# A change to a kernel

A Trainium2 kernel in raw Bass. Each change is traced through the code before it is run; then its result is given, and at the end why.

## The inputs

From the reference program:

~~~python
D_MODEL = 1024
BATCH = 1
SEQ = 256
DEPTH = 2
GRID_W = 64
CTX_LEN = 256
HEAD_DIM = 64
AXIS_DIM = HEAD_DIM // 2
ROPE_THETA = 10000.0
EPS = 1e-6
Q_BLOCK = 128
N_MOD = 6
GLA_HEADS = 4
GLA_DK = 64
GLA_DV = 128
GLA_GATE_RANK = 16
GLA_GATE_NORM = 16.0
GLA_CHUNK = 64
ATT_HEADS = 8
ATT_KV_HEADS = 2
SWA_HEADS = 16
SWA_KV_HEADS = 2
SWA_WINDOW = 128
MOE_GROUPS = 4
MOE_EXPERTS_PER_GROUP = 4
MOE_TOPK = 2
D_EXPERT = 256
EVEN_WIDTHS = (GLA_HEADS * GLA_DK, GLA_HEADS * GLA_DK, GLA_HEADS * GLA_DV, GLA_HEADS * GLA_DV,
               2 * GLA_GATE_RANK, ATT_HEADS * HEAD_DIM, ATT_KV_HEADS * HEAD_DIM, ATT_KV_HEADS * HEAD_DIM)
EVEN_IN = sum(EVEN_WIDTHS)
EVEN_MIX = GLA_HEADS * GLA_DV + ATT_HEADS * HEAD_DIM
ODD_Q = SWA_HEADS * HEAD_DIM
ODD_KV = SWA_KV_HEADS * HEAD_DIM
ODD_IN = ODD_Q + 2 * ODD_KV
ODD_MIX = ODD_Q
N_EVEN = (DEPTH + 1) // 2
N_ODD = DEPTH // 2
DEPTH_2 = 4
N_MIXERS = 4
RMS_EPS = 1e-6
NEG_INF = -1e30
TINY = 1e-30
A_HEADS = D_MODEL // HEAD_DIM
def setup_inputs(seed=0):
    out = dict(first_inputs(seed))
    for name, value in second_inputs(seed + 1).items():
        if name != "x":
            out[name + "_2"] = value
    return out
def setup_inputs(seed=0):
    import zlib
    import numpy as np
    out = dict(_drawn_inputs(seed))
    spreads = {}
    factors = {'norm_mix': 2.797,
     'gla_gate_b': 2.914,
     'gla_out_norm': 5.802,
     'att_q_norm': 8.0,
     'att_k_norm': 8.0,
     'swa_sink': 8.0,
     'swa_q_norm': 8.0,
     'swa_k_norm': 8.0,
     'router_group_b': 55.698,
     'router_expert_b': 18.489,
     'a_cmp_pos_k_2': 14.43,
     'b_sub_gain_2': 29.808,
     'norm_ffn': 3.551,
     'norm_post_2': 4.157}
    for name, (base, spread) in spreads.items():
        noise = np.random.default_rng([zlib.crc32(name.encode()), seed]).standard_normal(out[name].shape)
        drawn = base * np.exp(spread * noise) if base else spread * noise
        out[name] = jnp.asarray(drawn.astype(out[name].dtype))
    for name, factor in factors.items():
        out[name] = (out[name] * factor).astype(out[name].dtype)
    return out
~~~

## The kernel

This version passes the check below. Parts that the changes do not touch are left out, as marked.

~~~python
from contextlib import ExitStack
import numpy as np
import concourse.bass as bass
from concourse import mybir
F32 = mybir.dt.float32
F32R = mybir.dt.float32r
U32 = mybir.dt.uint32
ACT = mybir.ActivationFunctionType
ALU = mybir.AluOpType
AX = mybir.AxisListType
P = 128
S = 256
D = 1024
KT = D // P
LAT, CTX = 0, 1
NT = 2 * S // P
LT = S // P
HALF = 4 * 512
SLOTS = 3
NEG = -1e30
EPS = 1e-6
TINY = 1e-30
HD = 64
# ... lines 24 to 37 left out
GATE_AT = {2: 2560, 3: 3072, 4: 2560, 5: 3072}
# ... lines 39 to 56 left out
C_PATTERNS = ((128, 1), (512, 4), (2048, 16))
def alibi(n):
    return [float(np.float32(2.0 ** (-8.0 * (i + 1) / n))) for i in range(n)]
def fields(table):
    at, out = 0, {}
    for name, width in table:
        out[name] = (at, at + width)
        at += width
    return out, at
SMALL, N_SMALL = fields([
    ("cond", KT * 2), ("mod_b", 2 * 48), ("norm_mix", 2 * KT), ("norm_ffn", 2 * KT), ("norm_pre", 4 * KT),
    ("gate_b", 4), ("att_q", HD), ("att_k", HD), ("swa_q", HD), ("swa_k", HD), ("gla_norm", GLA_DV),
    ("sub_gain", 2 * HD), ("router_b", 2 * 20), ("sink", 16), ("lam", 4 * HD), ("pos_k", 16), ("pos_v", 16),
    ("router_w", 2 * KT * 20), ("lr_w", KT * 32), ("gl_w", KT * 48), ("gate_w", 2 * 256),
    ("w2_k", 2 * 128), ("w2_v", 2 * 64)])
CONST, N_CONST = fields([("ident", P), ("causal", LT * S), ("rope", LT * 64), ("pick", 2),
                         ("gla_masks", 2 * 7 * P)])
# ... lines 74 to 80 stand in the diff
     ("in1", 5), ("out1", 4), ("experts1", 3 * NE), ("in2", 2 * IN_BLOCKS[2]), ("compress", 4), ("out2", 4)]
    + [(f"{kind}{i}", 2 * n) for i in (3, 4, 5) for kind, n in (("in", IN_BLOCKS[i]), ("out", 2))])
AFTER_TILES = 3 * NE - len(RING_CHUNKS)
def const_arrays():
    p = np.arange(P)
    t = np.arange(S).reshape(LT, P)
    k = np.arange(S)
    dist = t[:, :, None] - k[None, None, :]
    causal = np.where(dist >= 0, -dist, NEG)
    inv = (np.float32(10000.0) ** (-np.arange(0, 32, 2, dtype=np.float32) / np.float32(32))).astype(np.float32)
    row, col = (np.arange(S) // 64).astype(np.float32), (np.arange(S) % 64).astype(np.float32)
# ... lines 92 to 94 left out
    for n, m in enumerate(LEVELS[1:]):
# ... lines 96 to 99 left out
    band[:, :, :S] = np.where(np.abs(dist) <= 128, 0.0, NEG)
# ... lines 101 to 103 left out
    cmp_bias = np.where(cd[:, :, None, :] >= 0, -sl[None, None, :, None] * cd[:, :, None, :], NEG)
    dil = np.stack([np.where((dist >= 0) & (dist <= w) & (dist % d == 0), -dist, NEG) for w, d in C_PATTERNS])
    def pack(a):
        return np.moveaxis(a, -2, 0).reshape(P, -1).astype(np.float32)
    pick = (p[:, None] % 32 == np.arange(2)[None, :]).astype(np.float32)
    const = np.concatenate([np.eye(P), pack(causal), pack(rope), pick, pack(masks)], 1)
    before = (p[:, None] < p[None, :]).astype(np.float32)
    e = np.arange(NE)
    def row(v):
        return np.broadcast_to(v, (P, len(v)))
    late = np.concatenate([pack(band), np.moveaxis(cmp_bias, 1, 0).reshape(P, -1),
# ... lines 115 to 121 stand in the diff
def chunks_of(w):
    r = by_rows(w)
    out = []
# ... lines 125 to 130 left out
def gates_first(i, w):
    return np.concatenate([w[:, GATE_AT[i]:GATE_AT[i] + D], w[:, 0:GATE_AT[i]]], 1)
# ... lines 133 to 145 left out
def host_layout(a):
# ... lines 147 to 177 left out
    for at in range(0, P, 32):
# ... lines 179 to 197 left out
    const, late, dilated = const_arrays()
# ... lines 199 to 203 left out
class Banks:
    def __init__(self, banks, full, free):
        self.banks, self.full, self.free = banks, full, free
        self.fills = self.drains = 0
    def take(self, pe):
        n = self.fills
        if n >= len(self.banks):
            pe.wait_ge(self.free, n - len(self.banks) + 1)
        self.fills += 1
        return self.banks[n % len(self.banks)]
    def drained(self, pe, fills=None):
        fills = self.fills if fills is None else fills
        if fills:
            pe.wait_ge(self.free, fills)
    def filled_bank(self, eng):
        self.drains += 1
        eng.wait_ge(self.full, self.drains)
        return self.banks[(self.drains - 1) % len(self.banks)]
# ... lines 222 to 224 left out
    def next(self, semaphore, n=1):
        self.count[semaphore.name] = self.count.get(semaphore.name, 0) + n
        self.eng.wait_ge(semaphore, self.count[semaphore.name])
def early_half(i, u, n_u):
    n, rest = divmod(u - n_u // (4 if i == 0 else 8), max(1, n_u // 12))
    return n if rest == 0 and 0 <= n < 2 * SLOTS else None
def build_program(nc, d_x, d_ctx, d_w, d_small, d_post, d_const, d_late, d_dilated, d_out, layers=6):
    with ExitStack() as stack:
        def sb(name, *shape):
            return stack.enter_context(nc.sbuf_tensor(name, [P, *shape], F32))
        def sem(name):
            return stack.enter_context(nc.semaphore(name))
# ... lines 237 to 240 left out
        bank = [stack.enter_context(nc.psum_tensor(f"bank{i}", [P, 512], F32)) for i in range(8)]
        with ExitStack() as zone:
            x, ring, hT_flat, Z, mix, arena = (zone.enter_context(t) for t in shared(F32))
        x_r, ring_low, hT_r, Z_r, mix_r, arena_r = (stack.enter_context(t) for t in shared(F32R))
        ring_high = stack.enter_context(nc.sbuf_tensor("ring_high", [P, SLOTS, HALF], F32R))
        rows = sb("rows", 2 * D)
# ... lines 247 to 259 left out
        earlier = stack.enter_context(nc.sbuf_tensor("earlier", [P, P], mybir.dt.bfloat16))
# ... lines 261 to 265 left out
        hT_spare = hT_flat[:, KT * S:]
# ... lines 267 to 283 left out
            lo, hi = LATE[name]
            return phase[:, lo:hi]
        band = late("band").rearrange("p (t k) -> p t k", t=LT)
# ... lines 287 to 293 stand in the diff
        slot_full = [sem(f"slot_full{s}") for s in range(SLOTS)]
        high_ready = sem("high_ready")
        low_ready = sem("low_ready")
# ... lines 297 to 302 left out
        s_full, s_free = sem("s_full"), sem("s_free")
        v_full, v_free = sem("v_full"), sem("v_free")
# ... lines 305 to 324 left out
        z_act_ready = sem("z_act_ready")
# ... lines 326 to 329 left out
        max_ready = sem("max_ready")
        probs_ready = sem("probs_ready")
        maps_ready = sem("maps_ready")
        probs_mixed = sem("probs_mixed")
        soft_in, soft_out = sem("soft_in"), sem("soft_out")
# ... lines 335 to 340 stand in the diff
        u_full, u_free = sem("u_full"), sem("u_free")
        d_full, d_free = sem("d_full"), sem("d_free")
        dve_step = sem("dve_step")
# ... lines 344 to 358 left out
        y_weighed = sem("y_weighed")
        A = Banks(bank[0:4], a_full, a_free)
        SC = Banks(bank[4:6], s_full, s_free)
# ... lines 362 to 367 stand in the diff
        whole = {}
        split_drains = []
        tenancy = []
        moe_at = {}
        zs = {0: Z[:, :].rearrange("p (t n) -> p t n", t=NT),
# ... lines 373 to 379 left out
        zo = {4: zs[0][:, :, D:2 * D], 2: Z[:, 0:2 * D].rearrange("p (t n) -> p t n", t=2)}
        def ar(lo, n):
            return arena[:, lo:lo + n]
        mod_bank, mod_turn_bank = bank[4], bank[5]
# ... lines 384 to 432 left out
        s_ring = [ar(4096 + 768 * b, 768) for b in range(2)] + [scratch[:, 0:768]]
        p_ring = [ar(5632 + 768 * b, 768) for b in range(3)]
        pT_ring = [hT_spare[:, 512 * b:512 * b + 512] for b in range(3)]
# ... lines 436 to 475 left out
        def _(act):
# ... lines 477 to 484 left out
            def mod_copy(rows, n=1):
                for _ in range(min(n, MOD_STEPS - mod_copies[0])):
                    mod_copies[0] += 1
                    act.wait_ge(mod_full, mod_copies[0])
                    nc.scalar.activation(rows, mod_bank[:, :].rearrange("p (j n) -> p j n", j=4), ACT.Copy).then_inc(mod_copied, 1)
# ... lines 490 to 500 left out
            def chunk_high(n, full=None, halves=(0, 1)):
                slot = n % SLOTS
                act.wait_ge(slot_full[slot], 16 * (n // SLOTS + 1) if full is None else full)
                for h in halves:
                    half = slice(h * HALF // 2, (h + 1) * HALF // 2)
                    nc.scalar.activation(ring_high[:, slot, half], ring[:, slot, half], ACT.Copy).then_inc(high_ready, 1)
# ... lines 507 to 509 left out
            def out_high(i, u, n_u):
                m = early_half(i, u, n_u)
                if m is not None:
                    chunk_high(STREAM[f"out{i}"][0] + m // 2, halves=(m % 2,))
            def gate_silu(i):
# ... lines 515 to 518 left out
                n.then_inc(z_act_ready, 1)
# ... lines 520 to 522 left out
            def normed(t):
                seen.next(scale_ready)
                nc.scalar.activation(mix[:, t, :], x[:, t, :], ACT.Copy, scale=rstd[:, t:t + 1]).then_inc(normed_ready, 1)
            def features(T, scale_bias=None, split=None):
                per = 4 // T
                hT = hT4 if T == 4 else hT2
                for j in range(KT // per):
                    parts = []
                    for n in range(per):
                        for s in range(T // LT):
                            k = j * per + n
                            scale, bias = scale_bias(k, s) if scale_bias else (1.0, None)
# ... lines 535 to 543 left out
            def projected(blocks, first=None, scale=lambda t: 1.0, after=None, between=None):
                n_chunks = sum(w // 256 for _, _, w in blocks)
                start, made = 0, SLOTS
                for n, (dst, T, w) in enumerate(blocks):
# ... lines 548 to 551 left out
                    for t in range(T):
                        drain((dst(t), lambda b, w=w: b[:, 0:w], scale(t), None))
# ... lines 554 to 564 left out
            def q_features(dst, n_ft, T, scale):
                per = 4 // T
                for j in range(n_ft // per):
                    drain((dst[:, j * per * T * P:(j + 1) * per * T * P], lambda b: b[:, :], scale, None))
# ... lines 569 to 581 left out
            def pT_out(u, width):
                drain((pT_ring[u % 3][:, 0:width], lambda b, w=width: b[:, 0:w], 1.0, None))
            def pT_pair_out(u, width):
                b = PT.filled_bank(act)
                nc.scalar.activation(pT_ring[u % 3][:, 0:width], b[:, 0:width], ACT.Copy).then_inc(pt_free, 1)
# ... lines 587 to 591 left out
            def sparse_experts():
# ... lines 593 to 624 left out
                for t in range(NT):
                    act.wait_ge(y_back[t], 32)
                    nc.scalar.activation(gathered[:, t, 0, :], gathered[:, t, 0, :], ACT.Copy,
                                         scale=tile_weight[:, t:t + 1]).then_inc(y_weighed, 1)
# ... lines 629 to 741 left out
            def gla():
                for dst, scale in ((qT, QSCALE), (kT, 1.0)):
                    for f in range(2):
                        drain((dst[:, f, :], lambda b: b[:, :], scale, None))
# ... lines 746 to 748 left out
                nc.scalar.activation(X[1], X[1], ACT.Exp).then_inc(gate_soft, 1)
# ... lines 750 to 752 left out
                for n in range(len(LEVELS) + 1):
                    seen.next(expo_in)
                    nc.scalar.activation(X[n % 2], X[n % 2], ACT.Exp, scale=1.0 / GLA_GATE_NORM).then_inc(expo_out, 1)
# ... lines 756 to 768 left out
                i.then_inc(z_act_ready, 1)
            def attention_heads(i):
                if i == 0:
# ... lines 772 to 774 left out
                    for s in range(2):
                        keys = 512 if s == 0 else 256
                        n_u = LT * 8
                        for u in range(n_u + 2):
# ... lines 779 to 781 left out
                            if u < n_u:
                                seen.next(max_ready)
                                exp_probs(u, bank[2 + u % 4][:, 0:keys], p_ring[u % 3][:, 0:keys], s * 16 + u).then_inc(probs_ready, 1)
# ... lines 785 to 788 left out
                else:
# ... lines 790 to 793 left out
                    for u in range(n_u + 2):
# ... lines 795 to 797 left out
                        if u < n_u:
                            seen.next(max_ready)
                            exp_probs(u, bank[2 + u % 4][:, :], p_ring[u % 3][:, 0:512], u, scale=head_rstd[:, root_of(u):root_of(u) + 1])
                            nc.scalar.activation(esink[:, u:u + 1], sm("sink")[:, u % 16:u % 16 + 1], ACT.Exp,
                                                 bias=nmax[:, u:u + 1]).then_inc(probs_ready, 1)
# ... lines 803 to 805 left out
            def second_layer(i):
# ... lines 807 to 825 left out
                if i == 2:
                    drain((scratch[:, 0:S], lambda b: b[:, 0:S], 1.0, None))
                    drain(*[(zs[2][:, t, 3584:3632], lambda b, t=t: b[:, t * 48:(t + 1) * 48], rstd[:, t:t + 1], None)
# ... lines 829 to 841 left out
            def sparse():
# ... lines 843 to 851 left out
                nc.scalar.activation(gates.rearrange("p (t n) -> p t n", t=LT), zs[2][:, :, 3584:3632], ACT.Exp,
                                     scale=-1.0).then_inc(cmp_out, 1)
                def gelu_exp(src):
                    g = gelu_t[0:60, src * 256:(src + 1) * 256]
                    seen.next(cmp_in)
                    nc.scalar.activation(g, g, ACT.Exp, scale=-1.0).then_inc(cmp_out, 1)
                gelu_exp(0)
                def compressed(u):
# ... lines 860 to 880 left out
                    if u in CMP_SCORE:
                        seen.next(cmp_in)
                        nc.scalar.activation(cmp_s[:, :], cmp_s[:, :], ACT.Exp).then_inc(cmp_out, 1)
# ... lines 884 to 891 left out
                for u in range(n_u + 2):
                    if u < n_u:
# ... lines 894 to 899 left out
                        exp_probs(u, s_ring[u % 3][:, nk:2 * nk], p_ring[u % 3][:, nk:2 * nk], 2 * u + 1).then_inc(probs_ready, 1)
# ... lines 901 to 904 left out
            def differential():
                seen.next(cmp_in)
                nc.scalar.activation(lam[:, 2:4], lam[:, 0:2], ACT.Exp).then_inc(cmp_out, 1)
                n_u = LT * 8
                for u in range(n_u + 3):
                    if u >= 3:
                        pT_out(u - 3, P * ((u - 3) // 8 + 1))
                    if u < n_u:
                        seen.next(max_ready)
                        nk = P * (u // 8 + 1)
                        exp_probs(u, s_ring[u % 3][:, 0:nk], p_ring[u % 3][:, 0:nk], 2 * u)
                        exp_probs(u, s_ring[u % 3][:, nk:2 * nk], p_ring[u % 3][:, nk:2 * nk], 2 * u + 1).then_inc(maps_ready, 1)
                        out_high(3, u, n_u)
            def dilated_heads():
                n_u = LT * 4
                for u in range(n_u + 3):
                    if u >= 3:
                        pT_out(u - 3, P * ((u - 3) // 4 + 1))
                    if u < n_u:
                        seen.next(max_ready)
                        nk = P * (u // 4 + 1)
# ... lines 926 to 949 stand in the diff
            for i in range(2, layers):
                second_layer(i)
        @block.tensor
        def _(pe):
# ... lines 954 to 1006 left out
            def transposes(src, T, half_ready=None):
                per = 4 // T
                for j in range(KT // per):
                    if half_ready and j % (KT // per // 2) == 0:
                        half_ready(j // (KT // per // 2))
                    b = A.take(pe)
                    for n in range(per):
                        for t in range(T):
                            i = nc.tensor.transpose(b[:, (n * T + t) * P:(n * T + t + 1) * P],
                                                    src[:, t, (j * per + n) * P:(j * per + n + 1) * P], ident)
                    i.then_inc(a_full, 1)
            def project(name, T, blocks, between=None):
                hT = split_views(name, T)
                low0 = seen.count.get("act_low", 0)
                for n, (tiles, w) in enumerate(blocks):
                    banks = [A.take(pe) for _ in range(tiles)]
# ... lines 1023 to 1082 left out
            def attend(n_u, score, turn, weigh, lag_events, lead=2, between=None, paired=False, turned=A):
                pT_at = {}
                for step in range(n_u + lead + 1):
# ... lines 1086 to 1091 left out
                    if lead <= step < n_u + lead:
# ... lines 1093 to 1097 left out
                        turn(u, b).then_inc(turned.full, 1)
                        pT_at[u] = turned.fills
                    if step > lead:
                        turned.drained(pe, pT_at[step - lead - 1])
                        weigh(step - lead - 1)
            def turn_blocks(src, n, b):
                for j in range(n):
                    i = nc.tensor.transpose(b[:, j * P:(j + 1) * P], src[:, j * P:(j + 1) * P], ident)
                return i
            def gla():
# ... lines 1108 to 1110 left out
                A.drained(pe)
                seen.next(mod_ready)
                gw = sm("gate_w", "p (d n) -> p d n", d=2)
                for d in range(2):
                    if d == 1:
                        mod_late(MOD_GATES)
                    for f in range(2):
                        b = V.take(pe)
                        nc.tensor.matmul(b[:, :], gw[:, d, f * P:(f + 1) * P], lrT, start=True,
                                         stop=True).then_inc(v_full, 1)
                def pair_products(blocks):
                    banks = [G.take(pe) for _ in range(2)]
# ... lines 1123 to 1151 left out
                G.drained(pe)
# ... lines 1153 to 1161 left out
                A.drained(pe)
# ... lines 1163 to 1186 left out
            def rows_of(h):
                return slice(64 * (h % 2), 64 * (h % 2) + 64)
            def first_attention(i):
                if i == 0:
# ... lines 1191 to 1197 left out
                    for s in range(2):
                        keys = 512 if s == 0 else 256
                        k0 = 0 if s == 0 else S
                        def score(u):
                            banks = [SQ.take(pe) for _ in range(2)]
                            for n in range(2):
                                h, qt = (u + n) % 8, u // 8
                                nc.tensor.matmul(banks[n][:, 0:keys], q4[rows_of(h), h // 2, s * S + qt * P:s * S + (qt + 1) * P],
                                                 k4[rows_of(h), h // 4, k0:512], start=True, stop=True).then_inc(q_full, 1)
                        def weigh(u):
                            h = u % 8
                            if h == 0:
                                out_bank[0] = V.take(pe)
                            for j in range(keys // P):
                                t = k0 // P + j
                                m = nc.tensor.matmul(out_bank[0][:, h * HD:(h + 1) * HD], pT_ring[u % 3][:, j * P:(j + 1) * P],
                                                     z[:, t, 2176 + (h // 4) * HD:2176 + (h // 4 + 1) * HD],
                                                     start=(j == 0), stop=(j == keys // P - 1))
                            if h == 7:
                                m.then_inc(v_full, 1)
                        attend(LT * 8, score, lambda u, b: turn_blocks(p_ring[u % 3], keys // P, b), weigh, probs_ready,
                               between=(lambda u: early_rows(0, NT, u)) if s == 0 else None, paired=True, turned=PT)
                else:
# ... lines 1221 to 1227 left out
                    q8 = aq.rearrange("p (f t) -> p f t", f=8)
                    k4 = ak[:, 0:1024].rearrange("p (v t) -> p v t", v=2)
                    def score(u):
                        banks = [SQ.take(pe) for _ in range(2)]
                        for n in range(2):
                            h, qt = (u + n) % 16, u // 16
                            nc.tensor.matmul(banks[n][:, :], q8[rows_of(h), h // 2, qt * P:(qt + 1) * P], k4[rows_of(h), h // 8, :],
                                             start=True, stop=True).then_inc(q_full, 1)
                    def weigh(u):
                        h = u % 16
                        if h % 8 == 0:
                            out_bank[0] = V.take(pe)
                        for t in range(NT):
                            m = nc.tensor.matmul(out_bank[0][:, (h % 8) * HD:(h % 8 + 1) * HD], pT_ring[u % 3][:, t * P:(t + 1) * P],
                                                 z[:, t, 1152 + (h // 8) * HD:1152 + (h // 8 + 1) * HD],
                                                 start=(t == 0), stop=(t == NT - 1))
                        if h % 8 == 7:
                            m.then_inc(v_full, 1)
                    attend(LT * 16, score, lambda u, b: turn_blocks(p_ring[u % 3], 4, b), weigh, probs_ready,
                           between=lambda u: early_rows(1, LT, u), paired=True, turned=PT)
            out_bank = [None]
            def router(i, T):
                project_narrow(T, sm("router_w", "p (l k n) -> p l k n", l=2, k=KT)[:, i], 20)
                pe.wait_ge(late_loaded, 16)
                A.drained(pe)
                fold(V.take(pe), T, "fold32", 20).then_inc(v_full, 1)
            def ranks(T):
# ... lines 1255 to 1258 left out
                for d in range(1, T):
                    nc.tensor.matmul(b[:, NE * d:NE * T], dense[:, 0:P], picks[:, 0:NE * (T - d)], start=False, stop=(d == T - 1),
                                     skip_group_check=True)
# ... lines 1262 to 1264 left out
                m.then_inc(v_full, 1)
            def sparse_experts():
                A.drained(pe)
                SC.drained(pe)
                V.drained(pe)
# ... lines 1270 to 1330 left out
            def experts(i):
# ... lines 1332 to 1336 left out
                A.drained(pe)
                SC.drained(pe)
                V.drained(pe)
# ... lines 1340 to 1398 left out
            def first_layer(i):
# ... lines 1400 to 1404 left out
                if i == 0:
# ... lines 1406 to 1408 left out
                    A.drained(pe)
                    gla()
                else:
                    project("first", NT, [(NT, 256)] + [(LT, 512)] * 2)
                    A.drained(pe)
# ... lines 1414 to 1416 left out
                V.drained(pe)
# ... lines 1418 to 1421 left out
                A.drained(pe)
# ... lines 1423 to 1430 left out
            def second_layer(i):
                pe.wait_ge(x_ready, 12 + LT * (i - 2))
                transposes(x, LT)
                def between(n):
                    if n == HEADS_AFTER[i]:
                        A.drained(pe, A.fills - LT)
                        n_ft = 6 if i == 4 else 8
                        for at in (0,) if i == 2 else (0, n_ft * P):
                            head_features(lambda t, f: zs[i][:, t, at + f * P:at + (f + 1) * P], n_ft, LT)
                        heads_turned[0] = A.fills
                project("project", LT, [(LT, 512)] * IN_BLOCKS[i], between)
                if i == 2:
                    project_narrow(LT, sm("gl_w", "p (k n) -> p k n", k=KT), 48)
                    A.drained(pe)
                    fold(A.take(pe), LT, "fold64", 48).then_inc(a_full, 1)
                    A.drained(pe)
                else:
# ... lines 1448 to 1454 stand in the diff
            def sparse():
                z = zs[2]
                seen.next(heads_ready)
# ... lines 1458 to 1461 left out
                for src in range(2):
                    b = V.take(pe)
# ... lines 1464 to 1471 left out
                    i.then_inc(v_full, 1)
# ... lines 1473 to 1475 left out
                q8 = aq.rearrange("p (f t) -> p f t", f=8)
                fills = {}
                def compressed(u):
# ... lines 1479 to 1486 left out
                    if u == CMP_KV:
                        A.drained(pe, fills["hidden"])
# ... lines 1489 to 1499 left out
                    if u in CMP_SCORE:
                        qt = CMP_SCORE.index(u)
                        A.drained(pe, fills["kv"])
                        banks = [SC.take(pe) for _ in range(2)]
                        for h in range(16):
# ... lines 1505 to 1507 left out
                            if h >= 14:
                                i.then_inc(s_full, 1)
# ... lines 1510 to 1516 left out
                    if u in CMP_OUT:
                        A.drained(pe, fills["probs"])
# ... lines 1519 to 1525 left out
                k8 = ak.rearrange("p (b v t) -> p b v t", b=2, v=4)
                def score(u):
                    qt = u // 16
                    nk = P * (qt + 1)
                    banks = [SC.take(pe) for _ in range(2)]
                    for br in range(2):
                        for n in range(2):
                            h = (u + n) % 16
                            i = nc.tensor.matmul(banks[n][:, br * nk:(br + 1) * nk], q8[rows_of(h), h // 2, qt * P:(qt + 1) * P],
                                                 k8[rows_of(h), br, h // 4, 0:nk], start=True, stop=True)
                            if br == 1:
                                i.then_inc(s_full, 1)
                def weigh(u):
# ... lines 1539 to 1547 left out
                    if h % 4 == 3:
                        m.then_inc(v_full, 1)
                attend(LT * 16, score, lambda u, b: turn_blocks(p_ring[u % 3], 2 * (u // 16 + 1), b), weigh, probs_ready,
                       between=compressed, paired=True)
            def differential():
                z = zs[3]
                q8 = aq.rearrange("p (f t) -> p f t", f=8)
                k8 = ak.rearrange("p (f t) -> p f t", f=8)
                def score(u):
                    h, qt = u % 8, u // 8
                    nk = P * (qt + 1)
                    for m in range(2):
                        b = SC.take(pe)
                        nc.tensor.matmul(b[:, 0:nk], q8[rows_of(m), h, qt * P:(qt + 1) * P],
                                         k8[rows_of(m), h, 0:nk], start=True, stop=True).then_inc(s_full, 1)
                def weigh(u):
                    h, qt = u % 8, u // 8
                    if h % 4 == 0:
                        out_bank[0] = V.take(pe)
                    for j in range(qt + 1):
                        m = nc.tensor.matmul(out_bank[0][:, (h % 4) * P:(h % 4 + 1) * P], pT_ring[u % 3][:, j * P:(j + 1) * P],
                                             z[:, j, 2048 + h * P:2048 + (h + 1) * P], start=(j == 0), stop=(j == qt))
                    if h % 4 == 3:
                        m.then_inc(v_full, 1)
                attend(LT * 8, score, lambda u, b: turn_blocks(p_ring[u % 3], u // 8 + 1, b), weigh, probs_mixed)
            def dilated_heads():
# ... lines 1574 to 1576 left out
                def score(u):
                    h, qt = u % 4, u // 4
                    nk = P * (qt + 1)
                    for part in ((0, 1), (2,)):
                        b = SC.take(pe)
                        for n, g in enumerate(part):
                            hh = g * 4 + h
                            i = nc.tensor.matmul(b[:, n * nk:(n + 1) * nk], q6[rows_of(hh), hh // 2, qt * P:(qt + 1) * P],
                                                 k6[rows_of(hh), hh // 2, 0:nk], start=True, stop=True)
                        i.then_inc(s_full, 1)
                def weigh(u):
                    h, qt = u % 4, u // 4
                    if h % 2 == 0:
                        out_bank[0] = V.take(pe)
                    for j in range(qt + 1):
                        m = nc.tensor.matmul(out_bank[0][:, (h % 2) * 256:(h % 2 + 1) * 256], pT_ring[u % 3][:, j * P:(j + 1) * P],
                                             z[:, j, 1536 + h * 256:1536 + (h + 1) * 256], start=(j == 0), stop=(j == qt))
                    if h % 2 == 1:
                        m.then_inc(v_full, 1)
                attend(LT * 4, score, lambda u, b: turn_blocks(p_ring[u % 3], u // 4 + 1, b), weigh, probs_mixed)
            def stick():
# ... lines 1598 to 1619 stand in the diff
            seen.next(cond_ready)
            for i in range(min(layers, 2)):
                first_layer(i)
            for i in range(2, layers):
                second_layer(i)
        @block.vector
        def _(dve):
            seen = Seen(dve)
            own = {}
            ve = nc.vector
            def signal(ins, semaphore):
                ins.then_inc(semaphore, 1)
                own[semaphore.name] = own.get(semaphore.name, 0) + 1
                return own[semaphore.name]
            def then(ins, semaphore=dve_step):
                dve.wait_ge(semaphore, signal(ins, semaphore))
            def vbank():
                return V.filled_bank(dve)
            def over(v, n):
                return v.unsqueeze(2).broadcast_to([P, v.shape[1], n])
            def under(v, n):
                return v.unsqueeze(1).broadcast_to([P, n, v.shape[1]])
# ... lines 1642 to 1644 left out
            def chunk_low(n, ready=None, halves=(0, 1)):
                slot = n % SLOTS
                if ready is None:
                    if 0 in halves:
                        splits[0] += 1
                    ready = 2 * splits[0]
                for h in halves:
                    half = slice(h * HALF // 2, (h + 1) * HALF // 2)
                    dve.wait_ge(high_ready, ready + (h - 1))
                    ve.tensor_tensor(ring_low[:, slot, half], ring[:, slot, half], ring_high[:, slot, half],
                                     ALU.subtract).then_inc(low_ready, 1)
# ... lines 1656 to 1658 left out
            def out_low(i, u, n_u):
                m = early_half(i, u - 3, n_u)
                if m is not None:
                    chunk_low(STREAM[f"out{i}"][0] + m // 2, halves=(m % 2,))
# ... lines 1663 to 1760 left out
            def gla():
# ... lines 1762 to 1772 left out
                dve.wait_ge(gate_in, own["gate_in"])
# ... lines 1774 to 1781 left out
                def halves(v, m):
# ... lines 1783 to 1828 left out
                dve.wait_ge(pairs_free, own["pairs_free"])
# ... lines 1830 to 1873 left out
                    def out(u):
                        qt = u // 8
                        b = vbank()
                        at = s * 16 + qt * 8
                        then(ve.reciprocal(rsum[:, 0:8], sums[:, at:at + 8]))
                        signal(ve.tensor_tensor(mix[:, 2 * s + qt, 512:1024].rearrange("p (h d) -> p h d", h=8),
                                                b[:, :].rearrange("p (h d) -> p h d", h=8), over(rsum[:, 0:8], HD), ALU.mult), v_free)
# ... lines 1881 to 1891 left out
            def reuse(u):
                if u >= 3:
                    seen.next(probs_ready)
# ... lines 1895 to 1897 left out
                def out(u):
                    b = vbank()
                    at = u - 7
                    then(ve.tensor_tensor(rsum[:, 0:8], sums[:, at:at + 8], esink[:, at:at + 8], ALU.add))
                    then(ve.reciprocal(rsum[:, 0:8], rsum[:, 0:8]))
                    c = (at % 16) * HD
                    signal(ve.tensor_tensor(mix[:, at // 16, c:c + 512].rearrange("p (h d) -> p h d", h=8),
                                            b[:, :].rearrange("p (h d) -> p h d", h=8), over(rsum[:, 0:8], HD), ALU.mult), v_free)
# ... lines 1906 to 2190 left out
            def second_layer(i):
# ... lines 2192 to 2211 left out
                dve.wait_ge(x_ready, own["x_ready"])
# ... lines 2213 to 2216 left out
            def biased(u, bias, slope, maps, split=False):
                nk = bias.shape[1]
                dst = s_ring[u % 3][:, 0:maps * nk].rearrange("p (m k) -> p m k", m=maps)
                if split:
# ... lines 2221 to 2223 left out
                    dve.wait_ge(s_free, n)
# ... lines 2225 to 2382 left out
            def dilated_heads():
                dve.wait_ge(dilated_loaded, 16)
# ... lines 2385 to 2403 left out
                for u in range(n_u + 5):
# ... lines 2405 to 2408 left out
                    out_low(4, u, n_u)
                    if u >= 5 and (u - 5) % 2 == 1:
                        v, b = u - 5, vbank()
# ... lines 2412 to 2414 left out
                        then(ve.tensor_tensor(mix[:, v // 4, c:c + 512].rearrange("p (h d) -> p h d", h=2),
                                              b[:, :].rearrange("p (h d) -> p h d", h=2), over(r, 256), ALU.mult), v_free)
                        if v == 1:
# ... lines 2418 to 2451 stand in the diff
            dve.wait_ge(small_loaded, 16)
            dve.wait_ge(const_loaded, 16)
            for i in range(min(layers, 2)):
# ... lines 2455 to 2458 left out
        def _(pool):
# ... lines 2460 to 2478 left out
            def add_sums(i):
                T = NT if i == 0 else LT
                pool.wait_ge(a_free, whole["gates2", i])
                for c in range(2 * T):
                    t, half = down_half(c)
                    pool.wait_ge(d_free, (NE - 2) * 2 * T + c + 1)
                    nc.gpsimd.tensor_tensor(mix[:, t, half], mix[:, t, half], gate_rows[:, t // LT, half], ALU.mult).then_inc(sum_gated, 1)
                    seen.next(sum_gated)
                    nc.gpsimd.tensor_tensor(x[:, t, half], x[:, t, half], mix[:, t, half], ALU.add).then_inc(sum_added, 1)
# ... lines 2488 to 2517 left out
                nc.gpsimd.tensor_copy(earlier[:, :], late("before")).then_inc(earlier_ready, 1)
# ... lines 2519 to 2524 left out
            if layers > 1:
                of_tiles(NT)
                for lo, hi in ((0, Q_ROOTS), (Q_ROOTS, Q_ROOTS + 16), (Q_ROOTS + 16, Q_ROOTS + 32)):
                    of_heads(lo, hi, HD)
                of_tiles(LT)
                add_sums(1)
            for i in range(2, layers):
                of_rows(LT, scale_ready)
                if i == 3:
                    for g in range(4):
                        of_heads(4 * g, 4 * g + 4, 2 * HD)
# ... lines 2536 to 2540 left out
                    nc.gpsimd.tensor_scalar(ss[:, t:t + 1], ss_half[:, t, 1:2], 1.0 / D, ss[:, t:t + 1], ALU.mult, ALU.add).then_inc(mean_ready, 1)
                    seen.next(mean_ready)
                    nc.gpsimd.tensor_tensor(rstd[:, t:t + 1], ss[:, t:t + 1], half_neg[:, 0:1], ALU.pow).then_inc(rstd_ready, 1)
# ... lines 2544 to 2550 stand in the diff
            sp.dma_start(small[:, 0:n_early], d_small[:, 0:n_early]).then_inc(small_loaded, 16)
            sp.dma_start(x[:, 0:LT, :], d_x.rearrange("(t p) n -> p t n", p=P)).then_inc(x_loaded, 16)
            sp.dma_start(x[:, LT:NT, :], d_ctx.rearrange("(t p) n -> p t n", p=P)).then_inc(x_loaded, 16)
            n_res = N_CONST - 2 * 7 * P
            sp.dma_start(const[:, :], d_const[:, 0:n_res]).then_inc(const_loaded, 16)
            def load(n):
                if n == STREAM["in0"][0] + SLOTS:
                    sp.dma_start(small[:, n_early:], d_small[:, n_early:]).then_inc(small_loaded, 16)
                if n == STREAM["mod_late"][0]:
                    sp.dma_start(phase[:, 0:2 * 7 * P], d_const[:, n_res:N_CONST]).then_inc(masks_loaded, 16)
                if n == STREAM["out0"][0] + SLOTS:
# ... lines 2562 to 2668 left out
~~~

## The check

Each version is built for the chip and then run in the instruction-level simulator with its race detector on. The run must end, and the outputs must be finite and agree with the reference within bounds. A version can fail by a data race, a semaphore race, a deadlock, NaN or inf, wrong values, a read of memory that it has not written, or a refusal by the build. The simulator fills memory that was never written with NaN and refuses most reads of bytes that still belong to an earlier tile.

## Change 1, to the kernel above

~~~diff
--- before.py
+++ after.py
@@ -74,7 +74,7 @@
 LATE, N_LATE = fields([("band", LT * 512), ("cmp_bias", LT * 16 * CMP_N), ("cmp_valid", LT * CMP_N),
                        ("before", P), ("one", 1), ("e128", NE), ("e15", NE), ("spare", 8), ("fold32", 20), ("fold64", 48)])
 PHASE = max(2 * 7 * P, N_LATE)
-DILATED, N_DILATED = fields([("dilated", 3 * LT * S), ("strict", LT * S)])
+DILATED, N_DILATED = fields([("dilated", 3 * LT * S), ("earlier_keys", P), ("later_sum", P), ("whole_sum", P)])
 STREAM, N_LOADS = fields(
     [("mod_early", 2 * MOD_EARLY), ("in0", 9), ("mod_late", 2 * (MOD_STEPS - MOD_EARLY)), ("out0", 4),
      ("experts0", len(RING_CHUNKS)),
@@ -115,7 +115,8 @@
                            pack((cd >= 0).astype(np.float64)), before, np.ones((P, 1)),
                            row(P * e), row(P * (NE - 1 - e)), row(np.arange(8)),
                            p[:, None] % 32 == np.arange(20), p[:, None] % 64 == np.arange(48)], 1)
-    dilated = np.concatenate([pack(dil), pack(np.where(dist > 0, 0.0, NEG))], 1)
+    dilated = np.concatenate([pack(dil), np.where(p[:, None] < p[None, :], 0.0, NEG), np.where(p[:, None] >= p[None, :], -1.0, 0.0),
+                              np.full((P, P), -1.0)], 1)
     return [np.ascontiguousarray(a, np.float32) for a in (const, late, dilated)]
 def by_rows(w):
     return w.reshape(-1, P, w.shape[1]).transpose(1, 0, 2)
@@ -287,7 +288,7 @@
         cmp_bias = late("cmp_bias").rearrange("p (t n) -> p t n", t=LT)
         cmp_valid = late("cmp_valid").rearrange("p (t n) -> p t n", t=LT)
         dilated = rows[:, 0:3 * LT * S].rearrange("p (g t k) -> p g t k", g=3, t=LT)
-        strict = rows[:, 3 * LT * S:4 * LT * S].rearrange("p (t k) -> p t k", t=LT)
+        earlier_keys, later_sum, whole_sum = (rows[:, DILATED[n][0]:DILATED[n][1]] for n in ("earlier_keys", "later_sum", "whole_sum"))
         gate_rows = rows[:, :].rearrange("p (s n) -> p s n", s=2)
         x_loaded, small_loaded, const_loaded = sem("x_loaded"), sem("small_loaded"), sem("const_loaded")
         late_loaded, dilated_loaded, post_loaded = sem("late_loaded"), sem("dilated_loaded"), sem("post_loaded")
@@ -335,6 +336,8 @@
         cmp_blk, cmp_hid, cmp_probs = sem("cmp_blk"), sem("cmp_hid"), sem("cmp_probs")
         pairs_full, pairs_free = sem("pairs_full"), sem("pairs_free")
         pt_full, pt_free, q_full = sem("pt_full"), sem("pt_free"), sem("q_full")
+        t_full, stick_probs, stick_summed = sem("t_full"), sem("stick_probs"), sem("stick_summed")
+        stick_soft = sem("stick_soft")
         cmp_in, cmp_out = sem("cmp_in"), sem("cmp_out")
         route_in, route_out = sem("route_in"), sem("route_out")
         g_full, g_free = sem("g_full"), sem("g_free")
@@ -362,6 +365,10 @@
         V = Banks(bank[6:8], v_full, v_free)
         PT = Banks(bank[0:2], pt_full, pt_free)
         SQ = Banks(bank[2:6], q_full, probs_ready)
+        ST = Banks(bank[4:6] + bank[0:4], t_full, stick_probs)
+        stick_mag = [arena[:, 4096 + 768 * b:4864 + 768 * b] for b in range(2)]
+        stick_sum = [arena[:, 5632 + 768 * b:6400 + 768 * b] for b in range(2)]
+        stick_p = [hT_spare[:, 768 * b:768 * (b + 1)] for b in range(2)]
         def root_of(u):
             return Q_ROOTS + 16 * (u % 16 // 8) + 8 * (u // 16) + u % 8
         G = Banks(bank[0:4], pairs_full, pairs_free)
@@ -926,24 +933,27 @@
                         exp_probs(u, s_ring[u % 3][:, 0:3 * nk], p_ring[u % 3][:, 0:3 * nk], u).then_inc(maps_ready, 1)
                         out_high(4, u, n_u)
             def stick():
-                n_u = LT * 16
-                for u in range(n_u + 3):
-                    if u >= 3:
-                        pT_out(u - 3, P * ((u - 3) // 16 + 1))
-                    if u < n_u:
-                        nk = P * (u // 16 + 1)
-                        mag = s_ring[u % 3][:, 512:512 + nk]
-                        seen.next(soft_in)
-                        nc.scalar.activation(mag, mag, ACT.Exp).then_inc(soft_out, 1)
+                for s in range(9):
+                    if s < 8:
+                        mag = stick_mag[s % 2]
+                        for n in range(2):
+                            seen.next(soft_in)
+                            b = ST.banks[(2 * s + n) % 6]
+                            nc.scalar.activation(mag[:, 384 * n:384 * (n + 1)], b[:, 0:384], ACT.Abs).then_inc(soft_out, 1)
+                        seen.next(soft_out, 2)
+                        nc.scalar.activation(mag, mag, ACT.Exp, scale=-1.0).then_inc(soft_out, 1)
                         seen.next(soft_out)
                         nc.scalar.activation(mag, mag, ACT.Ln, bias=1.0).then_inc(soft_out, 1)
                         seen.next(soft_out)
-                    if 1 <= u <= n_u:
-                        nk = P * ((u - 1) // 16 + 1)
-                        seen.next(max_ready)
-                        nc.scalar.activation(p_ring[(u - 1) % 3][:, 512:512 + nk], p_ring[(u - 1) % 3][:, 256:256 + nk],
-                                             ACT.Exp).then_inc(probs_ready, 1)
-                        out_high(5, u - 1, n_u)
+                    if s >= 1:
+                        for n in range(2):
+                            u = 2 * (s - 1) + n
+                            seen.next(stick_summed)
+                            nc.scalar.activation(stick_p[(s - 1) % 2][:, 384 * n:384 * (n + 1)], ST.banks[u % 6][:, 0:384],
+                                                 ACT.Exp).then_inc(stick_probs, 1)
+                    half = early_half(5, s, 8)
+                    if half is not None:
+                        chunk_high(STREAM["out5"][0] + half // 2, halves=(half % 2,))
             cond_silu()
             for i in range(min(layers, 2)):
                 first_layer(i)
@@ -1448,7 +1458,7 @@
                     A.drained(pe, heads_turned[0])
                 {2: sparse, 3: differential, 4: dilated_heads, 5: stick}[i]()
                 if i == 5:
-                    transposes(mix, LT, lambda half: V.drained(pe, V.fills - 1 + half))
+                    transposes(mix, LT, lambda half: V.drained(pe, V.fills - 2 + 2 * half))
                 else:
                     transposes(mix, LT, lambda half: seen.next(mix_ready))
                 project("project", LT, [(LT, 512)] * 2)
@@ -1598,22 +1608,49 @@
                 z = zs[5]
                 q8 = aq.rearrange("p (f t) -> p f t", f=8)
                 k8 = ak.rearrange("p (f t) -> p f t", f=8)
-                def score(u):
-                    h, qt = u % 16, u // 16
-                    nk = P * (qt + 1)
-                    b = SC.take(pe)
-                    nc.tensor.matmul(b[:, 0:nk], q8[rows_of(h), h // 2, qt * P:(qt + 1) * P], k8[rows_of(h), h // 2, 0:nk],
-                                     start=True, stop=True).then_inc(s_full, 1)
-                def weigh(u):
-                    h, qt = u % 16, u // 16
-                    if h % 8 == 0:
-                        out_bank[0] = V.take(pe)
-                    for j in range(qt + 1):
-                        m = nc.tensor.matmul(out_bank[0][:, (h % 8) * HD:(h % 8 + 1) * HD], pT_ring[u % 3][:, j * P:(j + 1) * P],
-                                             z[:, j, 2048 + h * HD:2048 + (h + 1) * HD], start=(j == 0), stop=(j == qt))
-                    if h % 8 == 7:
-                        m.then_inc(v_full, 1)
-                attend(LT * 16, score, lambda u, b: turn_blocks(p_ring[u % 3][:, 512:], u // 16 + 1, b), weigh, probs_ready)
+                def score(s):
+                    banks = [ST.take(pe) for _ in range(2)]
+                    f = s
+                    for j in range(LT):
+                        for n in range(2):
+                            m = nc.tensor.matmul(banks[n][:, (0, 256)[j]:(256, 384)[j]], k8[rows_of(n), f, j * P:(j + 1) * P],
+                                                 q8[rows_of(n), f, j * P:S], start=True, stop=True, skip_group_check=True)
+                            if j == LT - 1:
+                                m.then_inc(t_full, 1)
+                def suffix(s):
+                    seen.next(stick_soft)
+                    for n in range(2):
+                        b, soft = ST.banks[(2 * s + n) % 6], stick_sum[s % 2][:, 384 * n:384 * (n + 1)]
+                        nc.tensor.matmul(b[:, 0:384], later_sum, soft, start=False, stop=False, skip_group_check=True)
+                        nc.tensor.matmul(b[:, P:2 * P], whole_sum, soft[:, 2 * P:3 * P], start=False, stop=True,
+                                         skip_group_check=True).then_inc(stick_summed, 1)
+                def weigh(s):
+                    if s % 4 == 0:
+                        out_bank[:] = [V.take(pe) for _ in range(LT)]
+                    for n in range(2):
+                        h = 2 * s + n
+                        at = slice(h % 8 * HD, (h % 8 + 1) * HD)
+                        seen.next(stick_probs)
+                        p = stick_p[s % 2][:, 384 * n:384 * (n + 1)]
+                        v = [z[:, j, 2048 + h * HD:2048 + (h + 1) * HD] for j in range(LT)]
+                        m = nc.tensor.matmul(out_bank[0][:, at], p[:, 0:P], v[0], start=True, stop=True)
+                        if h % 8 == 7:
+                            m.then_inc(v_full, 1)
+                        nc.tensor.matmul(out_bank[1][:, at], p[:, P:2 * P], v[0], start=True, stop=False)
+                        m = nc.tensor.matmul(out_bank[1][:, at], p[:, 2 * P:3 * P], v[1], start=False, stop=True)
+                        if h % 8 == 7:
+                            m.then_inc(v_full, 1)
+                pe.wait_ge(dilated_loaded, 16)
+                for s in range(10):
+                    if s == 1:
+                        A.drained(pe)
+                    if s < 8:
+                        score(s)
+                    if 1 <= s < 9:
+                        suffix(s - 1)
+                    if s >= 2:
+                        weigh(s - 2)
+                out_bank[:] = [None]
             pe.wait_ge(const_loaded, 16)
             pe.wait_ge(small_loaded, 16)
             pe.wait_ge(dense_ready, 1)
@@ -2418,34 +2455,37 @@
                             seen.next(z_act_ready)
                         gate(4, v // 4, c, 512, v // 4 == LT - 1)
             def stick():
-                n_u = LT * 16
-                for u in range(n_u + 5):
-                    if u < n_u:
-                        nk = P * (u // 16 + 1)
-                        s = s_ring[u % 3]
-                        b = SC.filled_bank(dve)
-                        then(ve.tensor_tensor(s[:, 0:nk], b[:, 0:nk], strict[:, u // 16, 0:nk], ALU.add), s_free)
-                        then(ve.tensor_scalar(s[:, 256:256 + nk], s[:, 0:nk], 0.0, None, ALU.max))
-                        signal(ve.scalar_tensor_tensor(s[:, 512:512 + nk], s[:, 256:256 + nk], -2.0, s[:, 0:nk], ALU.mult, ALU.add), soft_in)
-                    if 1 <= u <= n_u:
-                        v = u - 1
-                        nk = P * (v // 16 + 1)
-                        s, p = s_ring[v % 3], p_ring[v % 3]
-                        seen.next(soft_out, 2)
-                        reuse(v)
-                        dve.wait_ge(soft_in, own["soft_in"])
-                        then(ve.tensor_tensor_scan(p[:, 0:nk][:, ::-1], s[:, 256:256 + nk][:, ::-1], s[:, 512:512 + nk][:, ::-1], 0.0,
-                                                   ALU.add, ALU.add))
-                        signal(ve.tensor_tensor(p[:, 256:256 + nk], s[:, 0:nk], p[:, 0:nk], ALU.subtract), max_ready)
-                    out_low(5, u, n_u)
-                    if u >= 5 and (u - 5) % 8 == 7:
-                        v, b = u - 5, vbank()
-                        if v == 7:
-                            seen.next(z_act_ready)
-                        c = (v % 16 - 7) * HD
-                        z = zs[5][:, v // 16, GATE_AT[5] + c:GATE_AT[5] + c + 512]
-                        signal(ve.tensor_tensor(mix[:, v // 16, c:c + 512], b[:, :], z, ALU.mult), v_free)
-                seen.next(probs_ready, 3)
+                def finish(s):
+                    seen.next(soft_out, 4)
+                    soft = stick_sum[s % 2]
+                    signal(ve.tensor_tensor(soft, soft, stick_mag[s % 2], ALU.add), stick_soft)
+                def out(half):
+                    if half == 0:
+                        seen.next(z_act_ready)
+                    at = slice(512 * half, 512 * (half + 1))
+                    for t in range(LT):
+                        b = vbank()
+                        z = zs[5][:, t, GATE_AT[5] + 512 * half:GATE_AT[5] + 512 * (half + 1)]
+                        signal(ve.tensor_tensor(mix[:, t, at], b[:, :], z, ALU.mult), v_free)
+                for s in range(10):
+                    if 1 <= s < 9:
+                        finish(s - 1)
+                    if s < 8:
+                        soft = stick_sum[s % 2]
+                        banks = [ST.filled_bank(dve) for _ in range(2)]
+                        for b in banks:
+                            v = b[:, :].rearrange("p (j q) -> p j q", j=2)[:, :, 0:P]
+                            m = signal(ve.tensor_tensor(v, v, under(earlier_keys, 2), ALU.add), soft_in)
+                        dve.wait_ge(soft_in, m)
+                        for n, b in enumerate(banks):
+                            m = ve.tensor_scalar(soft[:, 384 * n:384 * (n + 1)], b[:, 0:384], 0.0, None, ALU.max)
+                        then(m)
+                    half = early_half(5, s - 1, 8)
+                    if half is not None:
+                        chunk_low(STREAM["out5"][0] + half // 2, halves=(half % 2,))
+                    if s == 6:
+                        out(0)
+                out(1)
             scratch2 = scratch
             neg_sink = coef[:, 0:16]
             signal(ve.memset(mod_bank[:, :], 0.0), mod_cleared)
@@ -2544,7 +2584,7 @@
                 if i + 1 < layers:
                     load_post(i + 1, 12 + LT * (i - 1))
                 if i == 2 and layers > 4:
-                    pool.dma_start(rows[:, :], d_dilated).then_inc(dilated_loaded, 16)
+                    pool.dma_start(rows[:, 0:N_DILATED], d_dilated).then_inc(dilated_loaded, 16)
         @block.sync
         def _(sp):
             n_early = SMALL["lam"][0]
~~~

### Trace

1. The hunks in order.
   - `DILATED`: "strict" (512 columns) becomes three 128-column fields.
   - `const_arrays`: three new blocks replace the strict mask.
   - `rows` views: `earlier_keys`, `later_sum`, `whole_sum`.
   - Semaphores: `t_full`, `stick_probs`, `stick_summed`, `stick_soft`.
   - `ST` covers banks 4, 5, 0, 1, 2, 3; new views `stick_mag`, `stick_sum` (arena) and `stick_p` (`hT_spare`).
   - ACT `stick`: Abs, Exp, Ln and Exp over nine trips.
   - PE: the mix transposes wait on `V.fills - 2 + 2 * half`.
   - PE `stick`: `score`, `suffix`, `weigh`.
   - DVE `stick`: mask, max, finish, out.
   - Pool: the DMA fills `rows[:, 0:N_DILATED]`.

2. Constants. `pack(dil)` gives 3*2*256 = 1536 columns, and three 128-wide blocks make 1920, inside the 2048 of `rows`. Slices are 1536:1664, 1664:1792 and 1792:1920. PE executes `pe.wait_ge(dilated_loaded, 16)`; DVE waited for 16 in `dilated_heads`. Both readers have a wait behind the load.

3. Views. `stick_mag` takes arena 4096 to 5632 and `stick_sum` 5632 to 7168, inside the spans of the old `s_ring` and `p_ring`. `stick_p` takes 1536 columns of `hT_spare`, equal to three 512-wide `pT_ring` slots. No extent grows.

4. Do the ST banks still hold A or SC data? `score(0)` takes banks 4 and 5; layer 4's SC contents were read on the way to the probabilities PE already waited for. `score(1)` takes banks 0 and 1, preceded by `if s == 1: A.drained(pe)`. `score(2)` takes 2 and 3. `score(3)` takes 4 and 5 again and waits `stick_probs` at least 1 and 2, the final reads of pair 0. The handover closes.

5. Semaphore counts. ACT adds 2 Abs + 1 Exp + 1 Ln = 4 to `soft_out` per trip; its own waits consume 2, 1, 1 and DVE's `seen.next(soft_out, 4)` consumes 4. DVE gives two `soft_in`, ACT takes two. `stick_soft` moves by one, `stick_summed` and `stick_probs` by two. Each is incremented by one engine.

6. Is there a cycle? At trip 3, `score(3)` needs probabilities 0, which ACT issues in trip 1 after `suffix(0)` of PE step 1. `finish(2)` on DVE needs only ACT trip 2. At PE step 6, `weigh(4)` takes two V banks and needs `out(0)`; DVE runs `out(0)` in trip 6 after `finish(5)` and `score(6)`, and PE issues `score(6)` before `weigh(4)`. The V banks being read were signalled by `weigh(3)` in step 5. For `early_half(5, s, 8)`, `8 // 8 = 1` and the stride is 1, so ACT converts halves 0 to 5 at s = 1 to 6 and DVE follows at 2 to 7. The order runs forward.

7. Buffer reuse. `stick_sum[0]` is rewritten in DVE trip 2 after `t_full` of `score(2)`, which follows `suffix(0)` on PE; the Trainium skill's PSUM page says matmuls start and complete in program order. `stick_mag[0]` is rewritten by ACT after `soft_in` of trip 2, which follows `finish(0)`. `stick_p[0]` for pair 2 follows `stick_summed` from step 3; `weigh(0)` ran in step 2. All three are ordered.

8. Do DVE and ACT meet in a bank? After `dve.wait_ge(soft_in, m)`, DVE reads `b[:, 0:384]` for the max, while ACT, released by the same `soft_in`, reads those columns for Abs. Nothing orders these reads. The Trainium skill's PSUM page counts read against read on one bank and quadrant as a collision. The bytes are only read by both, so no value conflict follows from memory ordering; whether the detector reports such a pair is not in the printed lines. This stays a possible fault, dependent on overlap.

9. What do the written bits hold when `suffix` accumulates? Trip s = 0, bank 4. The j = 0 matmul writes columns 0:256, the j = 1 matmul writes 256:384, both with `start=True, stop=True`. Each `k8[..., j * P:(j + 1) * P]` is 128 wide, so both outputs cover all four quadrants. The Trainium skill's PSUM page says a `first_mm` matmul clears the bits over the whole 2 KiB bank on the quadrants it writes, leaving data. After j = 0, bits of 0:256 are set. After j = 1, bits of 0:256 are clear and only 256:384 are set. Bank 5 goes the same way; the interleaving over `n` does not alter it.

10. Does a later write restore those bits? DVE's mask add writes 0:128 and 256:384, but VectorE writes neither set nor clear bits, by the same page. The next TensorE write is `nc.tensor.matmul(b[:, 0:384], later_sum, soft, start=False, ...)`. In 0:256 the bit is clear, so it overwrites; in 256:384 it adds. The `whole_sum` matmul then adds to 128:256, now holding only the first suffix sum.

11. Follow the numbers. ACT computes `ST.banks[u % 6][:, 0:384]` through Exp. Columns 256:384 give exp(score - sum). Columns 0:256 give exp(-sum) with the score missing, and in 0:128 the -1e30 mask is gone too. For a masked key, `soft` is max(-1e30, 0) + ln(1 + 0) = 0, so query 0 gets sum 0 and weight 1 on all 128 keys of its block instead of none. The sums are nonnegative, so weights stay at most 1 and finite. All 16 heads are affected, and the result goes through `mix` into the last projection. `skip_group_check=True` changes no bit.

12. The remaining places. `weigh` takes two V banks per four pairs, so `V.fills - 2` covers columns 0:512 and `V.fills` the rest. In each out bank a head's matmuls finish before the next head's `start=True`, so clearing harms nothing there. These lines are sound.

13. Weighing. The cleared bits in `score` act on every schedule: the scores and causal mask of columns 0:256 are overwritten by the suffix sums. The shared read of step 8 is only possible as a reported conflict. The forecast is a run that ends with finite but wrong outputs.

Verdict before the run: it gives wrong values (chance of passing: 7 in 100).

### Result

The version failed with a data race.

~~~text
PsumBankConflict: PSUM bank conflict (core 0): DVE READ(bank4) and the earlier Activation READ(bank4) both use PSUM bank 4, partitions 0-31, and nothing orders them: the earlier instruction is Activation instruction #1390 and engine DVE is only synchronized with Activation instructions through #1387.
Prior Instruction I-2428 : ACT Activation wait:S[soft_in]>=1 out=[dt.float32@arena_float32_set+4096:[[8200, 128], [1, 384]]] in=[dt.float32@bank4_set:[[512, 128], [1, 384]], 0, 1, 0] func=ActivationFunctionType.Abs  update:S[soft_out]++1
Current Instruction I-14495 : DVE TensorScalarPtr wait:S[soft_in]>=2 out=[dt.float32@arena_float32_set+5632:[[8200, 128], [1, 384]]] in=[dt.float32@bank4_set:[[512, 128], [1, 384]], 0] op0=AluOpType.max reverse0=False op1=AluOpType.bypass reverse1=False apply_transpose=False is_tensor_scalar_addr=False is_scalar_tensor_tensor=False is_tensor_tensor_scan=False negate_second_output=False 
~~~

## Trying a fix

Step 8 found this: DVE's max (I-14495) and ACT's Abs (I-2428) both read bank4, DVE synchronized only through #1387, not #1390. One cure is for the max to precede the release of Abs. Steps 9 to 11 name a second fault: the second `start=True` clears bits `suffix` needs.

~~~diff
--- before.py
+++ after.py
@@ -1615,5 +1615,5 @@
                         for n in range(2):
                             m = nc.tensor.matmul(banks[n][:, (0, 256)[j]:(256, 384)[j]], k8[rows_of(n), f, j * P:(j + 1) * P],
-                                                 q8[rows_of(n), f, j * P:S], start=True, stop=True, skip_group_check=True)
+                                                 q8[rows_of(n), f, j * P:S], start=(j == 0), stop=True, skip_group_check=True)
                             if j == LT - 1:
                                 m.then_inc(t_full, 1)
@@ -2476,9 +2476,9 @@
                         for b in banks:
                             v = b[:, :].rearrange("p (j q) -> p j q", j=2)[:, :, 0:P]
-                            m = signal(ve.tensor_tensor(v, v, under(earlier_keys, 2), ALU.add), soft_in)
+                            m = signal(ve.tensor_tensor(v, v, under(earlier_keys, 2), ALU.add), dve_step)
+                        dve.wait_ge(dve_step, m)
+                        for n, b in enumerate(banks):
+                            m = signal(ve.tensor_scalar(soft[:, 384 * n:384 * (n + 1)], b[:, 0:384], 0.0, None, ALU.max), soft_in)
                         dve.wait_ge(soft_in, m)
-                        for n, b in enumerate(banks):
-                            m = ve.tensor_scalar(soft[:, 384 * n:384 * (n + 1)], b[:, 0:384], 0.0, None, ALU.max)
-                        then(m)
                     half = early_half(5, s - 1, 8)
                     if half is not None:
~~~

Each Abs now waits for the max on its own bank, and `soft_in` still rises by two a trip. The j = 1 matmul finds its bits clear after j = 0, overwrites columns 256:384 and leaves all 384 set, so both suffix products add to the masked scores. The wait before `finish` survives. The remaining risk is another hidden conflict at the layer handover or an effect in left-out lines; the recounted orders make a pass likely. Chance of passing: 86 in 100.

The patched version passed the check.

The pass confirms that with `soft_in` moved onto each max, no conflict is reported and the outputs agree; the patched version was not run on a chip. The patch cures both faults, although no run tested `start=(j == 0)` or the moved signal alone. It gives up the overlap of Abs with the max on the same bank, and lets the first Abs start only after both mask adds. The printed lines show no other place to mend.

## Why change 1 failed

The deciding rule, from the message and the Trainium skill's PSUM page, is that two engines' accesses to one bank and quadrant need an order, reads included. Before the change, DVE alone read the score bank and ACT worked on the SBUF copy in `s_ring`.

The second fault has its rule on the same page: a `first_mm` matmul clears the written bits of the whole bank on its quadrants, and a later matmul without it overwrites where they are clear.

A run of the failing version on a chip would be harmed where the reads overlap: the PSUM page measured ScalarE read against VectorE read on one bank and quadrant as `PSUM_COLLISION`, with colliding readers mostly getting wrong data. The second fault would give wrong values there whether or not the reads overlap. This kernel was not run on a chip.

The trace in hindsight. Step 8 found the very pair, then let it go: "The bytes are only read by both, so no value conflict follows from memory ordering". That misses what the PSUM page the step itself cites says, that colliding readers mostly get wrong data. It left "whether the detector reports such a pair" open and called the fault "dependent on overlap", although nothing ordered the pair on any schedule and the message reports that missing order. Putting `dve.wait_ge(soft_in, m)` beside ACT's `seen.next(soft_in)` shows one semaphore releasing both readers.

Step 13 then ranked it as only possible, although it arises in trip 0 before `suffix(0)`. Its forecast of a run that ends with finite but wrong outputs was therefore false: the run stopped at the conflict.

Steps 9 to 11 named a second fault, which follows from the PSUM page's zero region. The failing run stopped before it could show, so the wrong values they predict were never seen.

To carry over. When a change lets two engines access one PSUM bank on the same quadrant, find the wait that orders each such pair of accesses, reads included; one semaphore that releases both engines orders neither after the other.
